# A change to a kernel

A Trainium2 kernel in Tile. Each change is traced through the code before it is run; then its result is given, and at the end why.

## The inputs

From the reference program:

~~~python
D_MODEL = 1024
BATCH = 1
SEQ = 256
DEPTH = 4
N_MIXERS = 3
N_META = 16
BLOCK = 128
FRONT_PAD = BLOCK - N_META
EPS = 1e-6
ROPE_THETA = 10000.0
A_HEADS = 16
A_KV = 4
A_HD = 64
A_WIN = 128
A_W = A_HEADS * A_HD
A_KVW = A_KV * A_HD
A_IN = A_W + 2 * A_KVW + A_W
B_HEADS = 8
B_DK = 128
B_DV = 256
B_CONV = 4
B_QK = B_HEADS * B_DK
B_W = B_HEADS * B_DV
B_SIZES = (B_QK, B_QK, B_W, B_HEADS, B_HEADS, B_W, B_W)
B_IN = sum(B_SIZES)
C_HEADS = 8
C_DK = 128
C_DV = 128
C_CHUNK = 64
C_K = C_HEADS * C_DK
C_W = C_HEADS * C_DV
C_SIZES = (C_K, C_K, C_W, C_W)
C_IN = sum(C_SIZES)
N_A = (DEPTH + 2) // 3
N_B = (DEPTH + 1) // 3
N_C = DEPTH // 3
DEPTH_2 = 2
HEAD_DIM = 64
N_HEADS_MOBA = 4
N_HEADS_FOX = 4
N_HEADS_MLA = 4
N_HEADS_DIL = 4
W_MOBA = N_HEADS_MOBA * HEAD_DIM
W_FOX = N_HEADS_FOX * HEAD_DIM
W_DIL = N_HEADS_DIL * HEAD_DIM
MOBA_BLOCK = 256
MOBA_TOPK = 3
MOBA_Q_CHUNK = 64
Q_BLOCK = 128
MLA_Q_RANK = 192
MLA_KV_RANK = 128
MLA_NOPE_DIM = 64
MLA_ROPE_DIM = 32
def setup_inputs(seed=0):
    out = dict(first_inputs(seed))
    for name, value in second_inputs(seed + 1).items():
        if name != "x":
            out[name + "_2"] = value
    return out
def setup_inputs(seed=0):
    import zlib
    import numpy as np
    out = dict(_drawn_inputs(seed))
    spreads = {}
    factors = {'a_q_gain': 4.284,
     'a_k_gain': 4.012,
     'a_sinks': 5.639,
     'b_conv_b': 3.737,
     'c_gamma': 8.0,
     'b_forget_2': 5.495,
     'g_mla_q_2': 8.0,
     'g_mla_kv_2': 7.887,
     'g_post_mix_2': 3.051,
     'g_pre_ffn_2': 2.691,
     'g_post_ffn_2': 3.953}
    for name, (base, spread) in spreads.items():
        noise = np.random.default_rng([zlib.crc32(name.encode()), seed]).standard_normal(out[name].shape)
        drawn = base * np.exp(spread * noise) if base else spread * noise
        out[name] = __import__('jax').numpy.asarray(drawn.astype(out[name].dtype))
    for name, factor in factors.items():
        out[name] = (out[name] * factor).astype(out[name].dtype)
    return out
~~~

## The kernel

This version passes the check below. Parts that the changes do not touch are left out, as marked.

~~~python
from contextlib import ExitStack
import numpy as np
import concourse.bass as bass
import concourse.tile as tile
from concourse import mybir
from concourse._compat import with_exitstack
F32 = mybir.dt.float32
F32R = mybir.dt.float32r
BF = mybir.dt.bfloat16
I32 = mybir.dt.int32
U8 = mybir.dt.uint8
AF = mybir.ActivationFunctionType
ALU = mybir.AluOpType
AX = mybir.AxisListType.X
P = 128
DM = 1024
KD = DM // P
NM = 16
S = 256
T = NM + S
EPS = 1e-6
NEG = -1e30
NFF = 22
LATE = 7
MT = "f"
D_LQ, D_LK, D_FG, D_FT = 1, 2, 3, 4
D_QT, D_VT, D_SC, D_ST, D_PT, D_VA, GAP, START = 1.5, 1.5, 2, 1, 3, 1.5, 4, 12
CH = (4, 0)
MORE = (3,)
HOLD = 3
BANKS = ("mm", "s", "mm", "s", "mm", "t", "g")
THETA = 10000.0
WB = 4
WR = 5
PB = {"mm": 3, "s": 2, "t": 1, "g": 1, "a": 1}
BLOCKS = ((0, 16), (16, 144), (144, 272))
MT = "fi"
def _tile_order():
    seq = []
    for i in range(4):
        if i in (0, 3):
            seq += [(f"a{i}", KD, 2)] * 10 + [(f"ao{i}", 4, 4)] * 4
        elif i == 1:
            seq += [("bg", KD, 1)] + [("b", KD, 2)] * 32 + [("bo", 14, 1)] * 8 + [("bo", 2, 8)]
        else:
            seq += [("c", KD, 2)] * 16 + [("co", 4, 4)] * 2 + [("co", 2, 8)] * 2
    for l in range(2):
        seq += [(f"i{l}", KD, 2)] * 5 + [(f"up{l}", 0, 0)] + [(f"i{l}", KD, 2)] * 5 + [(f"i{l}", KD, 1)]
        seq += [(f"o{l}", 6, 2)] * 4 + [(f"o{l}", 2, 8)] + [(f"f{l}", KD, 2)] * NFF
        seq += [(f"d{l}", 11, 1)] * 16
    return seq
UPC = 2 * 512 + 768
def _cols(kt, nt):
    return kt * nt * P if kt else UPC
def _wtotal():
    return sum(P * _cols(kt, nt) for _, kt, nt in _tile_order())
class Cols:
    def __init__(self):
        self.n = 0
        self.at = {}
        self.size = {}
    def add(self, name, n):
        self.at[name] = self.n
        self.size[name] = n
        self.n += n
        return self
SM = Cols()
for _n, _c in (("ng", 32), ("gpm", 16), ("gqm", 16), ("gpf", 16), ("gqf", 16), ("aqg", 2), ("akg", 2),
               ("sink", 32), ("convw", 64), ("convb", 16), ("gb", 1), ("hg", 16), ("gam", 32), ("og", 8),
               ("bf", 2), ("gq", 4), ("gkv", 2)):
    SM.add(_n, _c)
CS = Cols()
# ... lines 73 to 76 left out
CB = Cols()
# ... lines 78 to 82 left out
    def put(name, a):
        if name in CB.at:
            cb[:, CB.at[name]:CB.at[name] + a.shape[1]] = a
        else:
            c[:, CS.at[name]:CS.at[name] + a.shape[1]] = a
# ... lines 88 to 163 left out
def kernel_body(ctx: ExitStack, tc: tile.TileContext, xt: bass.AP, pos: bass.AP, small: bass.AP,
# ... lines 165 to 168 left out
    V = nc.vector
    G = nc.gpsimd
    PE = nc.tensor
    cp = ctx.enter_context(tc.tile_pool(name="cp", bufs=1))
    wp = ctx.enter_context(tc.tile_pool(name="wp", bufs=3))
    dp = ctx.enter_context(tc.tile_pool(name="dp", bufs=2, space=bass.MemoryType.DRAM))
    pmx = ctx.enter_context(tc.tile_pool(name="pmx", bufs=1, space=bass.MemoryType.PSUM))
    sm = cp.tile([P, SM.n], F32, name="sm")
    nc.sync.dma_start(sm, small)
    HT = cp.tile([P, KD, T], F32, name="HT")
    for k in range(0, KD, 2):
        nc.sync.dma_start(HT[:, k:k + 2, :], xt[:, k:k + 2, :])
    def smc(name, i, n=1):
        o = SM.at[name] + i
        return sm[:, o:o + n]
    ones = cp.tile([P, P], F32, name="ones")
    V.memset(ones, 1.0)
    mid = cp.tile([P, 4], F32, name="mid")
    G.memset(mid, 0.0)
    G.memset(mid[:, 1:2], 1.0)
    K = {}
    def load_consts(names, name):
        o, n = CS.at[names[0]], sum(CS.size[x] for x in names)
        t = cp.tile([P, n], F32, name=name)
        nc.sync.dma_start(t, cst[:, o:o + n])
        for x in names:
            assert CS.at[x] + CS.size[x] <= o + n
            K[x] = t[:, CS.at[x] - o:CS.at[x] - o + CS.size[x]]
    def load_masks(names, name):
        o, n = CB.at[names[0]], sum(CB.size[x] for x in names)
        t = cp.tile([P, n // 2], I32, name=name)
        nc.sync.dma_start(t, cstb[:, o // 2:(o + n) // 2])
        for x in names:
            K[x] = t.bitcast(BF)[:, CB.at[x] - o:CB.at[x] - o + CB.size[x]]
    def first_consts():
        if "ident" not in K:
            load_consts(("ident", "blk", "permH", "E", "cosA", "sinA", "sel0", "inv", "sgnH", "sgnM", "selM", "selN"),
                        "ce")
    def load_cmask():
        t = cp.tile([P, 2 * T], I32, name="cmask")
        nc.sync.dma_start(t, cstm)
        K["cmask"] = t.bitcast(U8)
    seq = order or _tile_order()
    state = {"i": 0, "off": 0, "n": 0}
    SUB = 8
    def POOL(tag, n):
        return tag[0] == "a" and n >= 3 or tag[0] == "i" and n >= 3 or tag[:2] == "up" or tag[0] == "f" and n == 2
    class Chunk:
        def __init__(self, kt, n):
            self.kt = kt
            self.parts = []
        def hi(self, b):
            return self.parts[b // SUB][0][:, (b % SUB) * P:(b % SUB + 1) * P]
        def lo(self, b):
            return self.parts[b // SUB][1][:, (b % SUB) * P:(b % SUB + 1) * P]
    def chunk(tag):
# ... lines 225 to 232 left out
        for c0 in range(0, n, SUB * P):
            c1 = min(n, c0 + SUB * P)
            raw = wp.tile([P, SUB * P], F32, name="wraw", bufs=WR)
# ... lines 236 to 238 left out
            hi = pool.tile([P, SUB * P], F32R, name=x + "hi", bufs=bufs)
            lo = pool.tile([P, SUB * P], F32R, name=x + "lo", bufs=bufs)
# ... lines 241 to 253 left out
    def mm3(ps, c, b, xh, xl, first, last):
        PE.matmul(ps, c.hi(b), xh, start=first, stop=False)
        PE.matmul(ps, c.hi(b), xl, start=False, stop=False)
        PE.matmul(ps, c.lo(b), xh, start=False, stop=last)
    early = []
    def proj(c, m, X, t0, t1, k0=0, tag=None):
        ps = mx(tag or (early.pop(0) if early else "mm"))
        for k in range(c.kt):
            mm3(ps[:, :t1 - t0], c, m * c.kt + k, X[0][:, k0 + k, t0:t1], X[1][:, k0 + k, t0:t1], k == 0,
                k == c.kt - 1)
        return ps[:, :t1 - t0]
    def halves(c, m, X, t0, t1, k0=0):
        ps = mx(early.pop(0) if early else "mm")
        for k in range(c.kt):
            mm3(ps[:, :t1 - t0], c, m * c.kt + k, X[0][:, k0 + k, t0:t1], X[1][:, k0 + k, t0:t1], k == 0,
                k == c.kt - 1)
            if k == c.kt // 2 - 1:
                yield
        yield ps[:, :t1 - t0]
    def mx(tag):
        return pmx.tile([P, 512], F32, name="p" + tag, bufs=PB[tag])
    NR = ((-0.703952253, 0.703952253 * 2.38924456), (-0.5 * (1 + 3.1e-7), 1.5 * (1 + 3.1e-7)))
    def rsqrt(y, t, q):
        V.tensor_scalar(y.bitcast(I32), q.bitcast(I32), -0.5, float(0x5F1FFFF9), op0=ALU.mult, op1=ALU.add)
        for c1, c2 in NR:
            V.tensor_mul(t, y, y)
            V.scalar_tensor_tensor(t, t, c1, q, op0=ALU.mult, op1=ALU.mult)
            ins = V.scalar_tensor_tensor(y, t, c2, y, op0=ALU.add, op1=ALU.mult)
        return ins.ins
    def token_sums(ps, col, src, cuts):
        for b, c0 in enumerate(cuts):
            for i, t in enumerate(src):
                PE.matmul(ps[:, col + b:col + b + 1], t[:, c0:c0 + P], ones[:, 0:1], start=i == 0,
                          stop=i == len(src) - 1)
    def spread(ps, r, col, cuts):
        done = 0
        for b, c0 in enumerate(cuts):
            PE.matmul(ps[:, done:c0 + P], r[:, col + b:col + b + 1].to_broadcast([P, P]),
                      K["ident"][:, done - c0:], start=True, stop=True)
            done = c0 + P
    CUT_T, CUT_S = (0, 128, 144), (0, 128)
    XH = cp.tile([P, KD, T], F32R, name="XH")
    XL = cp.tile([P, KD, T], F32R, name="XL")
    def mview(wk, n, w):
        return (wk.tile([P, n, w], F32R, name="MH", bufs=1), wk.tile([P, n, w], F32R, name="ML", bufs=1))
    def sum_squares(ps, k, src, wk, n, late=False, cuts=None):
        sq = wk.tile([P, n if late else T], F32, name="nsq", bufs=KD if late else 3)
        act(sq[:, :n], src, AF.Square)
        if late:
            acc["sq"] = acc["sq"] + [sq] if k else [sq]
            if k == KD - 1:
                for t in acc["sq"][1:LATE]:
                    G.tensor_tensor(acc["sq"][0], acc["sq"][0], t, op=ALU.add)
                token_sums(ps, 0, acc["sq"][:1] + acc["sq"][LATE:], CUT_S)
        elif k == 0:
            acc["t"] = wk.tile([P, T], F32, name="nsa", bufs=1)
            acc["first"] = sq
        elif k < KD - 1:
            G.tensor_tensor(acc["t"][:, :n], sq[:, :n], (acc["first"] if k == 1 else acc["t"])[:, :n], op=ALU.add)
        elif cuts:
# ... lines 314 to 317 left out
    def keep_warm(src, n):
        ps = mx("s")
        for _ in range(n):
            PE.matmul(ps[:, :P], ones, src[:, :P], start=True, stop=True)
    def sum_late(ps, k, src, wk):
        sq = wk.tile([P, S], F32, name="nsl", bufs=4)
        acc["last"] = act(sq, src, AF.Square).ins
        if k == 0:
            acc["t"] = wk.tile([P, S], F32, name="nsb", bufs=1)
            acc["first"] = sq
        elif k < 5:
            G.tensor_tensor(acc["t"], sq, acc["first"] if k == 1 else acc["t"], op=ALU.add)
        elif k < KD - 1:
            acc[k] = sq
        else:
# ... lines 333 to 336 left out
    ENG = {mybir.EngineType.DVE, mybir.EngineType.Activation}
    def norm_in(wk, g, gi, t0, upd=None, cuts=None):
# ... lines 339 to 341 left out
        def lo(k):
            acc["lo"] = V.scalar_tensor_tensor(XL[:, k, t0:], HT[:, k, t0:], smc(g, gi + k),
                                               XH[:, k, t0:].bitcast(F32), op0=ALU.mult, op1=ALU.subtract).ins
        with ExitStack() as es:
            if upd:
                es.enter_context(tc.manual_schedule(engines=ENG))
                upd[0]()
            for k in range(KD):
                if upd:
                    upd[1](k, G if k else V)
                    if k > 1:
                        lo(k - 2)
                act(XH[:, k, t0:], HT[:, k, t0:], AF.Copy, scale=smc(g, gi + k))
                if not upd:
                    lo(k)
                sum_squares(ps, k, HT[:, k, t0:], wk, n, bool(upd), cuts)
            if upd:
                lo(KD - 2)
                lo(KD - 1)
        if cuts:
            R = wk.tile([P, T], F32, name="R", bufs=1)
            rs = wk.tile([P, 3, len(cuts)], F32, name="rtok", bufs=1)
# ... lines 364 to 369 left out
        Vv = wk.tile([P, T], F32, name="Vv", bufs=1)
        V.tensor_scalar(Vv[:, t0:], ps, 1.0 / DM, EPS, op0=ALU.mult, op1=ALU.add)
        R = wk.tile([P, T], F32, name="R", bufs=1)
        tmp = wk.tile([P, T], F32, name="rt", bufs=1)
        rsqrt(R[:, t0:], tmp[:, t0:], Vv[:, t0:])
        return R, Vv
    def silu2(wk, dst, ps, R, name):
        n = ps.shape[1]
        zr = wk.tile([P, T], F32, name=name + "r", bufs=2)
        V.tensor_mul(zr[:, :n], ps, R)
        th = wk.tile([P, T], F32, name=name + "t", bufs=2)
        act(th[:, :n], zr[:, :n], AF.Tanh, scale=0.5)
        V.scalar_tensor_tensor(dst, th[:, :n], 1.0, zr[:, :n], op0=ALU.add, op1=ALU.mult)
    def split_scaled(M, k, sl, src, c):
        hi, lo = M[0][:, k, sl], M[1][:, k, sl]
        act(hi, src, AF.Copy, scale=c)
        V.scalar_tensor_tensor(lo, src, c, hi.bitcast(F32), op0=ALU.mult, op1=ALU.subtract)
    def layer_a(i, j):
# ... lines 388 to 390 left out
        with tc.tile_pool(name=f"A{i}", bufs=2, reuse_waits="tile") as wk:
            R, Vv = norm_in(wk, "ng", 8 * i, 0)
            eV = wk.tile([P, T], F32, name="eV", bufs=1)
            V.tensor_scalar(eV, Vv, EPS, None, op0=ALU.mult)
            OS = wk.tile([P, 8, T], F32, name="OS", bufs=1)
            early[:] = ["mm", "mm", "mm", "s", "s"]
            M = mview(wk, 8, T)
            sc = [0]
            for hf in range(2):
# ... lines 400 to 405 left out
                sq = wk.tile([P, T], F32, name="sq")
                act(sq, psk, AF.Square)
                kg = wk.tile([P, T], F32, name="kg", bufs=1)
# ... lines 409 to 411 left out
                qq = wk.tile([P, T], F32, name="qq", bufs=1)
                V.scalar_tensor_tensor(qq, pss[:, :T], 1.0 / 64, eV, op0=ALU.mult, op1=ALU.add)
                rk = wk.tile([P, T], F32, name="rk", bufs=1)
                tmp = wk.tile([P, T], F32, name="rt", bufs=1)
# ... lines 416 to 419 left out
                a = wk.tile([P, T], F32, name="ra")
                b = wk.tile([P, T], F32, name="rb")
                V.tensor_mul(a, kg, K["cosA"])
                V.tensor_mul(b, pr[:, :T], K["sinA"])
                kp = wk.tile([P, 2, T], F32, name="kp")
# ... lines 425 to 428 left out
                vr = wk.tile([P, T], F32, name="vr", bufs=1)
                V.tensor_mul(vr, psv, R)
                vt = wk.tile([P, 3, P], F32, name="vt")
# ... lines 432 to 436 left out
                qp = wk.tile([P, 4, T], F32, name="qp")
                qq = wk.tile([P, T], F32, name="qq8", bufs=1)
                for n in range(4):
# ... lines 440 to 442 left out
                    sq = wk.tile([P, T], F32, name="sq")
                    act(sq[:, q0:], psq, AF.Square)
                    qg = wk.tile([P, T], F32, name="qg")
# ... lines 446 to 452 left out
                    a = wk.tile([P, T], F32, name="ra")
                    b = wk.tile([P, T], F32, name="rb")
# ... lines 455 to 457 left out
                rq = wk.tile([P, T], F32, name="rq", bufs=1)
                tmp = wk.tile([P, T], F32, name="rt", bufs=1)
                rsqrt(rq[:8, q0:], tmp[:8, q0:], qq[:8, q0:])
                rqT = wk.tile([P, 3, 8], F32, name="rqT")
# ... lines 462 to 469 left out
                if not last:
# ... lines 471 to 474 left out
                    s3 = wk.tile([P, 8, NM], F32, name="s3", bufs=1)
# ... lines 476 to 479 left out
                    st = wk.tile([P, 4, 8], F32, name="st", bufs=1)
# ... lines 481 to 496 left out
                    pT0 = wk.tile([P, P], F32, name="pT0", bufs=1)
# ... lines 498 to 503 left out
                for bq in (1, 2):
                    qs = slice(*BLOCKS[bq])
                    k0, k1 = (0, 144) if bq == 1 else (16, 272)
                    nk = k1 - k0
                    kb = ((0, 16), (16, 144)) if bq == 1 else ((0, 128), (128, 256))
                    mk = K["A1"] if bq == 1 else K["A2"]
                    pT = wk.tile([P, 2, 2, 4, P], F32, name="pT", bufs=1)
                    for n in range(4):
                        ps = mx(("s", "s", "mm")[sc[0] % 3])
                        sc[0] += 1
                        sv = ps[:, :2 * nk].rearrange("p (h k) -> p h k", h=2)
                        PE.matmul(sv, qp[:, n, qs], kp[:, :, k0:k1], start=True, stop=False)
                        PE.matmul(sv, K["identb"], mk[:, None, :].to_broadcast([P, 2, nk]), start=False, stop=True)
                        st = wk.tile([P, 8], F32, name="sta", bufs=3)
# ... lines 518 to 525 left out
                        p_ = wk.tile([P, 2, 256], F32, name="p_", bufs=3)
# ... lines 527 to 546 left out
                    for x in range(2):
                        for y in range(2):
                            kk = NM if (bq == 1 and y == 0) else P
                            PE.matmul(po[64 * x:64 * x + 64, :], vt[:kk, bq - 1 + y, 64 * x:64 * x + 64],
                                      pT[:kk, y, x].rearrange("p n t -> p (n t)"), start=y == 0, stop=y == 1)
                    nc.scalar.copy(OS[:, 4 * hf:4 * hf + 4, qs], po.rearrange("p (h k) -> p h k", h=4))
            for n in range(8):
                if n % 2 == 0:
                    c = chunk(f"a{i}")
                psz = proj(c, n % 2, (XH, XL), q0, T)
                zs = wk.tile([P, T], F32, name="zs", bufs=4)
# ... lines 558 to 561 left out
    def by_parts(tag, parts, M, q0, q1, take):
        k0 = 0
        for x, (kt, nt) in enumerate(parts):
            for n in range(KD):
                if n % nt == 0:
                    c = chunk(tag)
                assert c.kt == kt
                take(x, n, proj(c, n % nt, M, q0, q1, k0))
                yield
            k0 += kt
    def add_out(q0):
        def take(x, n, ps):
            V.tensor_add(HT[:, n, q0:], HT[:, n, q0:], ps)
        return take
    def w_out(tag, parts, M, q0):
        for _ in by_parts(tag, parts, M, q0, T, add_out(q0)):
            pass
    def layer_b():
        with tc.tile_pool(name="B", bufs=2, reuse_waits="tile") as wk:
            R, _ = norm_in(wk, "ng", 8, 0, cuts=CUT_T)
            M = mview(wk, 16, T)
# ... lines 583 to 588 left out
            gt = wk.tile([P, T], F32, name="gt", bufs=1)
# ... lines 590 to 592 left out
            ab = wk.tile([P, T], F32, name="ab", bufs=1)
            V.tensor_scalar(ab[0:8], fx, -1.0, None, op0=ALU.mult)
            lf = wk.tile([P, T], F32, name="lf", bufs=1)
# ... lines 596 to 600 left out
            aa = wk.tile([P, T], F32, name="aa", bufs=1)
            zz = wk.tile([P, T], F32, name="zz", bufs=1)
# ... lines 603 to 606 left out
            mm_ = wk.tile([P, 2, T], F32, name="mm_", bufs=1)
# ... lines 608 to 612 left out
            dr = dp.tile([8, 2, T], F32, name="drb")
# ... lines 614 to 617 left out
            bT = wk.tile([P, 3, 8], F32, name="bT", bufs=1)
            nc.scalar.copy(bT[:NM, 0, :], pt[:NM, 0:8])
            nc.scalar.copy(bT[:, 1:3, :], pt[:, 8:24].rearrange("p (a b) -> p a b", a=2))
            SC = 0.25 * 128.0 ** -0.5
            for h in range(8):
                nb = wk.tile([P, 2, T], F32, name="nb")
                nc.gpsimd.dma_start(nb, dr[h:h + 1].to_broadcast([P, 2, T]))
                c0_ = wk.tile([P, T], F32, name="c0", bufs=1)
                c1_ = wk.tile([P, S], F32, name="c1", bufs=1)
                c2_ = wk.tile([P, P], F32, name="c2", bufs=1)
# ... lines 628 to 637 left out
                for n in range(2):
                    ps = proj(c, n, (XH, XL), 0, T)
                    raw = wk.tile([P, T + 3], F32, name="cv")
                    G.memset(raw[:, 0:3], 0.0)
                    V.tensor_mul(raw[:, 3:], ps, R)
                    ac = wk.tile([P, T], F32, name="ac", bufs=1)
# ... lines 644 to 648 left out
                    th = wk.tile([P, T], F32, name="th")
                    act(th, ac, AF.Tanh, scale=0.5)
                    r = wk.tile([P, T], F32, name=f"qk{n}")
# ... lines 652 to 655 left out
                vt = wk.tile([P, 3, 2, P], F32, name="vt")
                for n in range(2):
                    ps = proj(c, n, (XH, XL), 0, T)
                    vr = wk.tile([P, T], F32, name="vr", bufs=1)
# ... lines 660 to 673 left out
                def contract(ps, l0, l1, l2):
                    PE.matmul(ps[:, :T], l0, c0_[:NM], start=True, stop=False)
                    PE.matmul(ps[:, 16:T], l1, c1_, start=False, stop=False)
                    PE.matmul(ps[:, 144:T], l2, c2_, start=False, stop=True)
                cs = wk.tile([P, T], F32, name="cs", bufs=1)
# ... lines 679 to 685 left out
                dd = wk.tile([P, T], F32, name="dd", bufs=1)
# ... lines 687 to 691 left out
                n2 = wk.tile([P, 2, T], F32, name="n2")
                sq = wk.tile([P, 2, T], F32, name="sq", bufs=1)
                for n in range(2):
# ... lines 695 to 697 left out
                    og = wk.tile([P, T], F32, name="og")
# ... lines 699 to 706 left out
                rs = wk.tile([P, T], F32, name="rs", bufs=1)
                tmp = wk.tile([P, T], F32, name="rt", bufs=1)
                rsqrt(rs, tmp, dd)
                c = chunk("b")
                for n in range(2):
                    ps = proj(c, n, (XH, XL), 0, T)
                    zs = wk.tile([P, T], F32, name="zs")
# ... lines 714 to 718 left out
    def layer_c():
        with tc.tile_pool(name="C", bufs=2, reuse_waits="tile") as wk:
            R, _ = norm_in(wk, "ng", 16, 0, cuts=CUT_T)
            M = mview(wk, 8, T)
            early[:] = ["mm", "mm", "mm", "s", "s"]
            gm = smc("gam", 0, 32).rearrange("p (t g) -> p t g", g=4)
            lbt = wk.tile([P, 8, 8], F32, name="lbt", bufs=1)
# ... lines 726 to 736 left out
            cc = wk.tile([P, 3, 8], F32, name="cc", bufs=1)
# ... lines 738 to 742 left out
            def nxt():
                if tiles["n"] % 2 == 0:
                    tiles["c"] = chunk("c")
                tiles["n"] += 1
                yield from halves(tiles["c"], (tiles["n"] - 1) % 2, (XH, XL), 0, T)
                while late and late[0][0] <= tiles["n"]:
                    late.pop(0)[1]()
            def steps_of(use):
                def run():
                    for ps in nxt():
                        if ps is None:
                            yield
                        else:
                            use(ps)
                    yield
                return run
            def make(h):
                s = dict(h=h)
                def q_(ps):
                    s["q2"] = wk.tile([P, T], F32, name="q2", bufs=4)
                    silu2(wk, s["q2"], ps, R, "q")
                def f_(ps):
                    fr = wk.tile([P, T], F32, name="fr")
                    V.tensor_mul(fr, ps, R)
                    act(fr, fr, AF.Tanh, scale=0.5)
                    tot = wk.tile([P, T], F32, name="tot", bufs=4)
                    V.tensor_scalar(tot, fr, cc[:, 1, h:h + 1], cc[:, 0, h:h + 1], op0=ALU.mult, op1=ALU.add)
                    ks = wk.tile([P, T], F32, name="ks", bufs=4)
                    V.tensor_scalar(ks, fr, cc[:, 2, h:h + 1], cc[:, 1, h:h + 1], op0=ALU.mult, op1=ALU.add)
                    PT = wk.tile([P, 400], F32, name="PT", bufs=4)
                    G.memset(PT[:, 0:T], 0.0)
                    qp = wk.tile([P, T], F32, name="qp", bufs=4)
                    G.tensor_tensor(qp, s["q2"], tot, op=ALU.mult)
                    s.update(tv=tot, ks=ks, PT=PT, qp=qp)
                def v_(ps):
                    vr = wk.tile([P, T], F32, name="vr")
                    V.tensor_mul(vr, ps, R)
                    def turn():
                        vt = wk.tile([P, 3, P], F32, name="vt", bufs=4)
                        pt = mx("t")
                        for y, (s0, s1) in enumerate(BLOCKS):
                            PE.transpose(pt[:s1 - s0, y * P:(y + 1) * P], vr[:, s0:s1], K["ident"])
                        nc.scalar.copy(vt[:NM, 0, :], pt[:NM, :P])
                        nc.scalar.copy(vt[:, 1:3, :], pt[:, P:3 * P].rearrange("p (a b) -> p a b", a=2))
                        s["vt"] = vt
                    late.append((tiles["n"] + 2, turn))
                def z_(ps):
                    s["zs"] = wk.tile([P, T], F32, name="zs", bufs=4)
                    silu2(wk, s["zs"], ps, R, "z")
                return s, [steps_of(u) for u in (q_, f_, v_, z_)]
            def level(s, l):
# ... lines 794 to 815 left out
                tn = wk.tile([P, T // 2], F32, name=f"tn{l % 2}", bufs=4)
                V.tensor_tensor(tn[:, :nt], tvv[:, :, 0], tvv[:, :, 1], op=ALU.mult)
                s["tv"] = tn[:, 1:] if l == 4 else tn
            def finish(hs):
                def across(s):
                    ks, qp, PT = s["ks"], s["qp"], s["PT"]
                    qx = wk.tile([P, P], F32, name="qx")
# ... lines 823 to 828 left out
                    pm = wk.tile([P, T], F32, name="pm")
# ... lines 830 to 832 left out
                def values(s):
                    vt, PT, pm = s["vt"], s["PT"], s["pm"]
                    po = mx("a")
                    PE.matmul(po[:, :T], vt[:NM, 0], pm[:NM], start=True, stop=False)
                    PE.matmul(po[:, 16:T], vt[:, 1], PT[:, 144:400], start=False, stop=False)
                    PE.matmul(po[:, 144:T], vt[:, 2], PT[:, 16:144], start=False, stop=True)
                    sq = wk.tile([P, T], F32, name="sq")
                    act(sq, po[:, :T], AF.Square)
                    o2 = wk.tile([P, T], F32, name="o2", bufs=4)
                    act(o2, po[:, :T], AF.Copy, scale=smc("og", s["h"]))
                    G.tensor_tensor(o2, o2, s["zs"], op=ALU.mult)
                    s.update(sq=sq, o2=o2)
                def sums():
                    rs = wk.tile([P, 3, 6], F32, name="rs")
                    pss = mx("g")
                    for x, s in enumerate(hs):
                        token_sums(pss, 3 * x, (s["sq"],), CUT_T)
                    V.tensor_scalar(rs[:, 0], pss[:, :6], 1.0 / 512, EPS, op0=ALU.mult, op1=ALU.add)
                    rsqrt(rs[:, 1], rs[:, 2], rs[:, 0])
                    for x, s in enumerate(hs):
                        s["rs"] = (rs[:, 1], 3 * x)
                def out(s):
                    pr = mx("g")
                    spread(pr, *s["rs"], CUT_T)
                    V.tensor_mul(s["o2"], s["o2"], pr[:, :T])
                    split_scaled(M, s["h"], slice(0, T), s["o2"], 0.25)
# ... lines 859 to 864 left out
            def output():
                for x, _ in enumerate(by_parts("co", ((4, 4), (2, 8), (2, 8)), M, 0, T, add_out(0))):
                    if x < KD or x % 2:
                        yield
            outs = output()
# ... lines 870 to 895 left out
    for n in ("cosH", "sinH", "cosM", "cosK", "sinM"):
        rt[n] = cp.tile([P, S], F32, name=n)
    def rope_tables(wk):
        pi_ = wk.tile([P, S], I32, name="pi")
        nc.gpsimd.dma_start(pi_, pos.to_broadcast([P, S]))
        ang = wk.tile([P, S], F32, name="ang")
        G.tensor_copy(ang, pi_)
        G.tensor_scalar(ang, ang, K["inv"], None, op0=ALU.mult)
        ah = wk.tile([P, S], F32R, name="ah")
        G.tensor_copy(ah, ang)
        G.tensor_tensor(ang, ang, ah.bitcast(F32), op=ALU.subtract)
        tr = wk.tile([P, S], F32, name="tr")
        G.memset(tr, 0.0)
        pr = wk.tile([P, S], F32, name="pr")
        nf = wk.tile([P, S], F32, name="nf")
        MAGIC = 1.5 * 2.0 ** 23
        def frac(x):
            G.tensor_scalar(nf, x, MAGIC, -MAGIC, op0=ALU.add, op1=ALU.add)
            G.tensor_tensor(x, x, nf, op=ALU.subtract)
# ... lines 915 to 922 left out
        def fold(x):
            G.tensor_scalar(pr, x, 0.5, None, op0=ALU.is_gt)
            G.tensor_tensor(x, x, pr, op=ALU.subtract)
            G.tensor_scalar(pr, x, -0.5, None, op0=ALU.is_lt)
            G.tensor_tensor(x, x, pr, op=ALU.add)
            G.tensor_scalar(x, x, 0.49999994, -0.49999994, op0=ALU.min, op1=ALU.max)
# ... lines 929 to 934 left out
    def rope_finish():
        cs_, tr = rt["tmp"]
        tp = 6.2831850
        act(cs_, cs_, AF.Sin, scale=tp)
        act(tr, tr, AF.Sin, scale=tp)
        for x in range(4):
            xs = slice(32 * x, 32 * x + 32)
            G.tensor_copy(rt["cosH"][xs], cs_[0:32])
            G.tensor_scalar(rt["sinH"][xs], tr[0:32], K["sgnH"][0:32, x % 2:x % 2 + 1], None, op0=ALU.mult)
        G.tensor_scalar(rt["sinM"], tr, K["sgnM"], None, op0=ALU.mult)
        G.tensor_scalar(rt["cosK"], cs_, K["selM"], None, op0=ALU.mult)
        G.tensor_scalar(rt["cosM"], rt["cosK"], K["selN"], None, op0=ALU.add)
    Y = cp.tile([P, KD, S], F32, name="Y")
    RP = cp.tile([P, 3, 2], F32, name="RP")
    def post_norm(wk, tag, M, g, gi, down=False, step=None):
        pss = mx("a")[:, :S]
        if down:
            for n in range(KD):
                ps = mx("mm")[:, :S]
                for x in range(2):
# ... lines 955 to 961 left out
            def take(x, n, ps):
                if x == 0:
                    nc.scalar.copy(Y[:, n], ps)
                else:
                    V.tensor_add(Y[:, n], Y[:, n], ps)
                    sum_late(pss, n, Y[:, n], wk)
                step(x, n)
            for _ in by_parts(tag, ((6, 2), (2, 8)), M, 0, S, take):
                pass
        def begin():
            V.tensor_scalar(RP[:, 2], pss[:, :2], 1.0 / DM, EPS, op0=ALU.mult, op1=ALU.add)
            V.scalar_tensor_tensor(RP[:, 0], pss[:, 2:4], 1.0 / DM, RP[:, 2], op0=ALU.mult, op1=ALU.add)
            rsqrt(RP[:, 1], RP[:, 2], RP[:, 0])
            acc["rs"] = mx("g")[:, :S]
            spread(acc["rs"], RP[:, 1], 0, CUT_S)
        def tile_(k, eng):
            V.scalar_tensor_tensor(Y[:, k], Y[:, k], smc(g, gi + k), acc["rs"], op0=ALU.mult, op1=ALU.mult)
            eng.tensor_tensor(HT[:, k, NM:], HT[:, k, NM:], Y[:, k], op=ALU.add)
        return begin, tile_
    class Flow:
        def __init__(self, start):
            self.t = self.now = self.n = 0
            self.due = []
            self.start = start
            self.turn = 0
        def later(self, units, fn):
            self.n += 1
            self.due.append((max(self.now, self.start) + units, self.n, fn))
        def in_turn(self, units, gap, fn):
            at = max(max(self.now, self.start) + units, self.turn)
            self.turn = at + gap
            self.n += 1
            self.due.append((at, self.n, fn))
        def unit(self, w=1):
            self.t += w
            while self.due and min(self.due)[0] <= self.t:
                x = min(self.due)
                self.due.remove(x)
                self.now = x[0]
                x[2]()
            self.now = self.t
        def rest(self):
            while self.due:
                self.unit()
    def layer_mix(l, upd):
        tg = f"i{l}"
        X = (XH, XL)
        with tc.tile_pool(name=f"M{l}", bufs=2, reuse_waits="tile") as wk:
            acc["pool"] = wk
            Rf, _ = norm_in(wk, "gpm", 8 * l, NM, upd, CUT_S if upd else None)
            R = Rf[:, NM:]
            M = mview(wk, 8, S)
# ... lines 1014 to 1021 left out
            def tile_(use):
                if tiles["n"] % 2 == 0:
                    tiles["c"] = chunk(tg)
                tiles["n"] += 1
                for ps in halves(tiles["c"], (tiles["n"] - 1) % 2, X, NM, T):
                    if ps is not None:
                        use(ps)
                    yield 1
            def together(uses):
                cs = [chunk(tg) for _ in range(len(uses) // 2)]
                tiles["n"] = len(uses)
                ps = [mx(early.pop(0))[:, :S] for _ in uses]
                for k in range(KD):
                    for x in range(len(uses)):
                        mm3(ps[x], cs[x // 2], x % 2 * KD + k, X[0][:, k, NM:], X[1][:, k, NM:], k == 0, k == KD - 1)
                    yield len(uses) / 4
                for f, p in zip(uses, ps):
                    f(p)
            def W(name, w=S, bufs=2):
                return wk.tile([P, w], F32, name=name, bufs=bufs)
            def rope(src, cos, sin, perm, dst=None):
                pr = mx("g")
                PE.matmul(pr[:, :S], perm, src, start=True, stop=True)
                a, b = W("ra"), W("rb")
                V.tensor_mul(a, src, cos)
                V.tensor_mul(b, pr[:, :S], sin)
                if dst is not None:
                    V.tensor_add(dst, a, b)
                return a, b
            zc, zx, zk = (W(n, bufs=1) for n in ("zc", "zx", "zk"))
            lat = {}
            def lat_norm(name, parts, n):
                pss = mx("g")
                for y, (t, o, _) in enumerate(parts):
                    sq = W("sq")
                    act(sq, t, AF.Square)
                    PE.matmul(pss[:, :S], o, sq, start=y == 0, stop=y == len(parts) - 1)
                qv = W("qv", bufs=1)
                V.tensor_scalar(qv, pss[:, :S], 1.0 / n, EPS, op0=ALU.mult, op1=ALU.add)
                rs = W("rs", bufs=1)
                tmp = W("rtm")
                rsqrt(rs, tmp, qv)
                res = []
                for y, (t, _, g) in enumerate(parts):
                    u = W("lu")
                    V.scalar_tensor_tensor(u, t, g, rs, op0=ALU.mult, op1=ALU.mult)
                    hi = wk.tile([P, S], F32R, name=f"lh{n}{y}", bufs=1)
                    lo = wk.tile([P, S], F32R, name=f"ll{n}{y}", bufs=1)
                    nc.scalar.copy(hi, u)
                    V.tensor_sub(lo, u, hi.bitcast(F32))
                    res.append((hi, lo))
                lat[name] = res
            fc = wk.tile([P, S], F32, name="fc", bufs=1)
            nb = wk.tile([P, 4, S], F32, name="nb", bufs=1)
            cumT = wk.tile([P, 2, 4], F32, name="cumT", bufs=1)
            def gates():
                f4, e4 = W("lu")[96:100], W("rtm")[96:100]
                V.tensor_scalar(f4, zx[96:100], smc("bf", l)[96:100], None, op0=ALU.add)
                V.tensor_scalar(e4, f4, -1.0, None, op0=ALU.mult)
                V.tensor_tensor(e4, e4, f4, op=ALU.min)
                act(e4, e4, AF.Exp)
                act(e4, e4, AF.Ln, bias=1.0)
                V.scalar_tensor_tensor(f4, f4, 0.0, e4, op0=ALU.min, op1=ALU.subtract)
                V.memset(e4, 0.0)
                V.tensor_tensor_scan(fc[96:100], f4, e4, 0.0, op0=ALU.add, op1=ALU.add)
                V.tensor_scalar(f4, fc[96:100], -1.0, None, op0=ALU.mult)
                dr = dp.tile([4, S], F32, name="drf")
                nc.gpsimd.dma_start(dr, f4)
                for h in range(4):
                    nc.gpsimd.dma_start(nb[:, h], dr[h:h + 1].to_broadcast([P, S]))
            def gates_turn():
                pt = mx("t")
                for b in range(2):
                    PE.transpose(pt[:, 4 * b:4 * b + 4], fc[96:100, b * P:(b + 1) * P], K["ident"][96:100, 96:100])
                nc.scalar.copy(cumT, pt[:, :8].rearrange("p (a b) -> p a b", a=2))
            def latents(q_):
                uses = [lambda ps, t=t: V.tensor_mul(t, ps, R) for t in (zc, zx, zk)]
                yield from together(uses + [q_])
                fl.later(D_LQ, lambda: lat_norm("q", [(zc, ones, smc("gq", 2 * l)),
                                                      (zx, K["ones192"], smc("gq", 2 * l + 1))], 192))
                fl.later(D_LK, lambda: lat_norm("k", [(zk, ones, smc("gkv", l))], 128))
                fl.later(D_FG, gates)
                fl.later(D_FG + D_FT, gates_turn)
            def value(ps, scaled, then):
                vr = W("vr")
                if scaled:
                    V.tensor_mul(vr, ps, R)
                else:
                    nc.scalar.copy(vr, ps)
                def turn():
                    vt = wk.tile([P, 2, P], F32, name="vt", bufs=3)
                    pt = mx("t")
                    for y in range(2):
                        PE.transpose(pt[:, y * P:(y + 1) * P], vr[:, y * P:(y + 1) * P], K["ident"])
                    nc.scalar.copy(vt, pt[:, :S].rearrange("p (a b) -> p a b", a=2))
                    then(vt)
                fl.later(D_VT, turn)
            def attend(kind, mt, p, qf, vt):
                pts = [wk.tile([P, 2, S], F32, name="pT0"), wk.tile([P, 2, P], F32, name="pT1")]
                def scores(b):
# ... lines 1122 to 1131 left out
                    st = wk.tile([P, 6], F32, name="st", bufs=3)
                    nm, dn, rd = (st[:, 2 * x:2 * x + 2] for x in range(3))
                    if kind == "fox":
                        sb = wk.tile([P, 2, S], F32, name="sb", bufs=1)
# ... lines 1136 to 1142 left out
                    p_ = wk.tile([P, 2, S], F32, name="p_")
# ... lines 1144 to 1152 left out
                    for x in range(2):
                        V.tensor_scalar(p_[:, x, :nk], p_[:, x, :nk], rd[:, x:x + 1], None, op0=ALU.mult)
                    fl.later(D_PT, lambda: turn(b, p_))
                    if b == 0:
                        fl.later(D_ST, lambda: scores(1))
                def turn(b, p_):
                    pt = mx("t")
                    for y in range(b + 1):
                        for x in range(2):
                            PE.transpose(pt[:, (2 * y + x) * P:(2 * y + x + 1) * P], p_[:, x, y * P:(y + 1) * P],
                                         K["ident"])
                    ptv = pt.rearrange("p (y x t) -> p y x t", y=2, x=2)
                    nc.scalar.copy(pts[0][:, :, b * P:(b + 1) * P], ptv[:, 0])
                    if b == 1:
                        nc.scalar.copy(pts[1], ptv[:, 1])
                        fl.later(D_VA, values)
                def values():
                    po = mx("a")
                    for x in range(2):
                        xs = slice(64 * x, 64 * x + 64)
                        PE.matmul(po[xs, :S], vt[:, 0, xs], pts[0][:, x], start=True, stop=False)
                    for x in range(2):
                        xs = slice(64 * x, 64 * x + 64)
                        PE.matmul(po[xs, P:S], vt[:, 1, xs], pts[1][:, x], start=False, stop=True)
                    hi, lo = M[0][:, mt, :], M[1][:, mt, :]
                    nc.scalar.copy(hi, po[:, :S])
                    V.tensor_sub(lo, po[:, :S], hi.bitcast(F32))
                return lambda: scores(0)
            def heads(kind, base, p):
                d = {}
                def q_(ps):
                    qr = W("qr")
                    V.scalar_tensor_tensor(qr, ps, 0.125, R, op0=ALU.mult, op1=ALU.mult)
                    if kind == "fox":
                        d["q"] = qr
                        return
                    d["q"] = W("q_", bufs=3)
                    fl.later(D_QT, lambda: rope(qr, rt["cosH"], rt["sinH"], K["permH"], d["q"]))
                def k_(ps):
                    kp = wk.tile([P, 2, S], F32, name="kp")
                    d["k"] = kp
                    G.memset(kp[64:128, 0, :], 0.0)
                    G.memset(kp[0:64, 1, :], 0.0)
                    if kind == "fox":
                        for x in range(2):
                            xs = slice(64 * x, 64 * x + 64)
                            V.tensor_mul(kp[xs, x, :], ps[xs], R[xs])
                        return
                    kr_ = W("krr")
                    V.tensor_mul(kr_, ps, R)
                    def turn():
                        a, b = rope(kr_, rt["cosH"], rt["sinH"], K["permH"])
                        for x in range(2):
                            xs = slice(64 * x, 64 * x + 64)
                            V.tensor_add(kp[xs, x, :], a[xs], b[xs])
                    fl.later(D_QT, turn)
                def qf(sv, b, nk):
                    PE.matmul(sv, d["q"][:, b * P:(b + 1) * P], d["k"][:, :, :nk], start=True, stop=False)
                if kind == "dil" and p == 0:
                    yield from latents(q_)
                else:
                    yield from tile_(q_)
                yield from tile_(k_)
                yield from tile_(lambda ps: value(ps, True, lambda vt: fl.in_turn(
                    D_SC, GAP, attend(kind, base + p, p, qf, vt))))
            def latent():
                kr = W("kr", bufs=1)
                rope(zx, rt["cosK"], rt["sinM"], K["permM"], kr)
                cu = chunk(f"up{l}")
                SCM = 96.0 ** -0.5
                ql, kl = Y[:, 0:4], Y[:, 4:8]
                cq, ck = lat["q"], lat["k"]
                for h in range(4):
                    ps = mx("mm")[:, :S]
                    for k in range(2):
                        mm3(ps, cu, 4 * k + h, cq[k][0], cq[k][1], k == 0, k == 1)
                    qs = W("qr")
                    act(qs, ps, AF.Copy, scale=SCM)
                    fl.later(D_QT, lambda qs=qs, h=h: rope(qs, rt["cosM"], rt["sinM"], K["permM"], ql[:, h]))
                    yield 0.5
                for h in range(4):
                    ps = mx("mm")[:, :S]
                    mm3(ps, cu, 8 + h, ck[0][0], ck[0][1], True, True)
                    V.tensor_add(kl[:, h], ps, kr)
                    yield 0.25
                for p in range(2):
                    ps = mx("mm")[:, :S]
                    mm3(ps, cu, 12 + p, ck[0][0], ck[0][1], True, True)
                    def qf(sv, b, nk, p=p):
                        for x in range(2):
                            PE.matmul(sv[:, x], ql[:, 2 * p + x, b * P:(b + 1) * P], kl[:, 2 * p + x, :nk], start=x == 0,
                                      stop=False)
                    value(ps, False, lambda vt, p=p, qf=qf: fl.in_turn(D_SC, GAP, attend("mla", 2 + p, p, qf, vt)))
                    yield 0.25
            def units():
                for p in range(2):
                    yield from heads("dil", 0, p)
                more = heads("fox", 4, 0)
                for _ in range(2):
                    yield next(more)
                yield from latent()
                yield from more
                yield from heads("fox", 4, 1)
                for p in range(2):
                    yield from heads("moba", 6, p)
            with tc.manual_schedule(engines={mybir.EngineType.PE}):
                for w in units():
                    fl.unit(w)
                def step(x, n):
                    if x == 0:
                        fl.unit(1.5)
                    if n == KD - 1:
                        fl.rest()
                return post_norm(wk, f"o{l}", M, "gqm", 8 * l, step=step)
    def layer_ffn(l, upd):
        X = (XH, XL)
        with tc.tile_pool(name=f"F{l}", bufs=2, reuse_waits="tile") as wk:
            acc["pool"] = wk
            Rf, _ = norm_in(wk, "gpf", 8 * l, NM, upd, CUT_S)
            R = Rf[:, NM:]
            M = mview(wk, NFF, S)
            for n in range(NFF):
# ... lines 1275 to 1277 left out
                gs = wk.tile([P, S], F32, name="gs")
# ... lines 1279 to 1282 left out
            return post_norm(wk, f"d{l}", M, "gqf", 8 * l, down=True)
    upd = None
    for st in stages:
        if st == 0:
            layer_a(0, 0)
        elif st == "r":
            first_consts()
            with tc.tile_pool(name="rope", bufs=1) as rp:
                rope_tables(rp)
                rope_finish()
        elif st == 1:
            with tc.tile_pool(name="rope", bufs=1, reuse_waits="tile") as rp:
# ... lines 1295 to 1302 left out
        elif st in (4, 6):
            upd = layer_mix((st - 4) // 2, upd)
        elif st in (5, 7):
            upd = layer_ffn((st - 5) // 2, upd)
    if upd:
        with tc.manual_schedule(engines=ENG):
            upd[0]()
            for k in range(KD):
                upd[1](k, V if k % 2 else G)
                nc.sync.dma_start(out[:, k, :], HT[:, k, T - out.shape[2]:])
    else:
        nc.sync.dma_start(out, HT[:, :, T - out.shape[2]:])
def _lay_out(a):
    f = {k: np.ascontiguousarray(v) for k, v in a.items()}
    r = np.arange
    def tiles(w, cols, nt):
        w = w[:, cols] if cols is not None else w
        k, n = w.shape
        kt, ntt = k // P, n // P
        w = w.reshape(kt, P, ntt, P)
        res = []
        for c in range(0, ntt, nt):
            res.append(np.ascontiguousarray(w[:, :, c:c + nt].transpose(1, 2, 0, 3)).reshape(-1))
        return res
    def by_parts(w, cut):
        res, k = [], 0
        for kt, nt in cut:
            res += tiles(w[k * P:(k + kt) * P], None, nt)
            k += kt
        return res
# ... lines 1333 to 1365 left out
    for l in range(2):
# ... lines 1367 to 1382 left out
        wk = f["w_mla_kv_up_2"][l].reshape(P, 4, 128)
# ... lines 1384 to 1390 left out
        parts[f"f{l}"] = tiles(gu.reshape(DM, 2 * NFF * P), None, 2)
        d = f["w_down_2"][l].reshape(2, 11, P, KD, P)
        parts[f"d{l}"] = [np.ascontiguousarray(d[x, :, :, n].transpose(1, 0, 2)).reshape(-1)
                          for n in range(KD) for x in range(2)]
    use = {k: 0 for k in parts}
    flat = []
# ... lines 1397 to 1399 left out
    wts = np.concatenate(flat)
    xt = np.concatenate([f["meta"], f["x"][0]], 0).T.reshape(KD, P, T).transpose(1, 0, 2)
    s = np.zeros((P, SM.n), np.float32)
    def put(name, v):
        s[:, SM.at[name]:SM.at[name] + v.shape[1]] = v
    def feat(v):
        return v.reshape(-1, P).T
# ... lines 1407 to 1421 left out
    put("hg", feat(f["b_h_gain"][0]))
    put("gam", f["c_gamma"].reshape(4, KD, P).transpose(2, 1, 0).reshape(P, 32))
    put("og", feat(f["c_o_gain"][0]))
    bf = np.zeros((P, 2), np.float32)
# ... lines 1426 to 1435 left out
_OUT_SHAPE = (P, KD, S)
def kernel(**inputs):
# ... lines 1438 to 1444 left out
    for name in ("xt", "pos", "small", "cst", "cstb", "cstm", "wts"):
        a = np.ascontiguousarray(laid[name])
        arrays[f"in_{name}_dram"] = a
        args.append(nc.dram_tensor(f"in_{name}_dram", a.shape, _mybir.dt.from_np(a.dtype), kind="ExternalInput").ap())
    args.append(nc.dram_tensor("out_0_dram", _OUT_SHAPE, _mybir.dt.float32, kind="ExternalOutput").ap())
# ... lines 1450 to 1455 left out
~~~

## The check

Each version is built for the chip and then run in the instruction-level simulator with its race detector on. The run must end, and the outputs must be finite and agree with the reference within bounds. A version can fail by a data race, a semaphore race, a deadlock, NaN or inf, wrong values, a read of memory that it has not written, or a refusal by the build. The simulator fills memory that was never written with NaN and refuses most reads of bytes that still belong to an earlier tile. Tile gives a tile its slot at its first write; tiles of one tag take their slots in the order in which the code first writes them, while other ready work may be reordered; a deadlock over slots is found when the kernel is built.

## Change 1, to the kernel above

~~~diff
--- before.py
+++ after.py
@@ -35,6 +35,7 @@
 PB = {"mm": 3, "s": 2, "t": 1, "g": 1, "a": 1}
 BLOCKS = ((0, 16), (16, 144), (144, 272))
 MT = "fi"
+GAP = 5
 def _tile_order():
     seq = []
     for i in range(4):
~~~

### Trace

1. The diff has one hunk: `GAP = 5` is added after `MT = "fi"`, so the module value goes from 4 (set in the `D_LQ` block) to 5. No tile, bank, shape or index is named. The only printed readers are the two `fl.in_turn(D_SC, GAP, ...)` calls in `layer_mix`, which set when each head pair's `scores(0)` is traced.

2. Mechanics. `in_turn` computes `at = max(max(self.now, self.start) + units, self.turn)` and then `self.turn = at + gap`. Due functions run inside `fl.unit(w)`, under `tc.manual_schedule(engines={mybir.EngineType.PE})`, so tensor-engine order is the traced order. A later `scores` therefore lengthens the life of its operands: `kp` (2 slots), `vt` (3), and for fox the query itself. For fox, `d["q"] = qr`, and `qr = W("qr")` has `bufs=2`.

3. First trips. `together` has four uses and 8 yields of 1, giving t=8. Each `tile_` adds 2. The dil 0 value is used at 11 and that of dil 1 at 17. The construction of `fl` is left out. With start 12, dil 0 turns at 13.5 and scores at 15.5, so turn becomes 19.5 (GAP 4) or 20.5 (GAP 5). With start 0, it scores at 14.5 and turn becomes 18.5 or 19.5. Dil 1 turns at 18.5 and asks for 20.5, which it gets in all four cases. The unseen start does not matter between these two values. Turn is then 24.5 or 25.5.

4. Middle trips. The fox 0 query is used at 19, taking a `qr` slot, and t=20. `latent` adds 4×0.5 + 4×0.25 + 2×0.25 and ends at 23.5. The mla 0 value is used at 23 and turns at 24.5, asking for 26.5: granted under both gaps. Turn is then 30.5 or 31.5. Mla 1 turns at 24.75 and scores at 30.5 or 31.5; turn is then 34.5 or 36.5. The fox 0 value is used at 26.5 and turns at 28, so fox 0 scores at 34.5 or 36.5. Its `scores(1)` follows by `D_ST`=1, at 35.5 or 37.5.

5. Does `vt` run short? The fox 1 value turns at 34 and is the sixth `vt`. Mla 0's `values` ran at 32, so mla 1, fox 0 and fox 1 fill exactly three slots. That much fits, and `kp` at this point holds fox 0 and fox 1, two of two.

6. Does `qr` run short? The four latent `qr` tiles are released by their ropes at 21.5 to 23. The fox 1 query is used at 28.5 and takes the second slot. Fox 0 and fox 1 now hold both. The moba 0 query tile takes t from 33.5 to 34.5, then `q_` runs at now=34.5, writing a new `qr` and queuing `rope(qr, ...)` at 34.5+1.5=36.

7. GAP 4: fox 0's `scores(1)`, the last reader of its query, is traced at 35.5, ahead of the rope at 36. The slot comes free before the tensor engine reaches the rope.

8. GAP 5: the unit to 35.5 runs mla 1's second turn. The unit to 36.5 (the first half of moba 0's key tile) runs due items in order: 36 the rope, then 36.5 fox 0's `scores(0)`. `scores(1)` is at 37.5. In `rope`, `PE.matmul(pr[:, :S], perm, src, ...)` reads moba 0's `qr`. That tile is written only once a slot is free. One slot is held until `scores(1)` of fox 0, the other by fox 1, whose `scores(0)` is at max(36, 41.5)=41.5. Both releasing matmuls stand behind the rope on the tensor engine.

9. Could another order break the cycle? The body of `scores` is partly left out, but its query matmul is the printed `qf`, `PE.matmul(sv, d["q"][:, b * P:(b + 1) * P], ...)`, called for each `b`, so the b=1 read belongs to `scores(1)`. Other engines may be reordered, yet none of them can free a `qr` that a queued matmul has still to read. The Trainium skill's PSUM page says matmuls start and complete in program order, so the rope cannot be overtaken on the chip either.

10. Forecast: the write of moba 0's `qr` waits for fox 0's last query matmul, which waits behind the rope, which waits for that write. The cycle follows from the traced order on every schedule, in the first mix layer, and should be found while slots are assigned at build time. No competing value fault or race was found ahead of it.

Verdict before the run: it deadlocks (chance of passing: 4 in 100).

### Result

The version deadlocked.

~~~text
DeadlockException: Deadlock detected!
Tile kp_10763 (needed by I-10764, InstMemset from kernel.py::1195) is waiting for a slot of tag 'kp' (without tag= or offset=, a tile's tag is its name) of pool 'M0' (bufs=2); all of that tag's slots are held by kp_10428, kp_10580.
Tile tb_10780 (needed by I-10781, InstTensorScalarPtr from kernel.py::1140) is waiting for a slot of tag 'tb' (without tag= or offset=, a tile's tag is its name) of pool 'M0' (bufs=2); all of that tag's slots are held by tb_10738, tb_10741.
Tile qr_10691 (needed by I-10692, InstTensorScalarPtr from kernel.py::1186) is waiting for a slot of tag 'qr' (without tag= or offset=, a tile's tag is its name) of pool 'M0' (bufs=2); all of that tag's slots are held by qr_10215, qr_10542.
Tile whi_10968 (needed by I-10970, InstTensorCopy from kernel.py::245) is waiting for a slot of tag 'whi' (without tag= or offset=, a tile's tag is its name) of pool 'wp' (bufs=4); all of that tag's slots are held by whi_10703, whi_10709, whi_10834, whi_10840.
Tile wraw_11181 (needed by I-11182, InstDMACopy from kernel.py::237) is waiting for a slot of tag 'wraw' (without tag= or offset=, a tile's tag is its name) of pool 'wp' (bufs=5); all of that tag's slots are held by wraw_10966, wraw_11019, wraw_11025, wraw_11107, wraw_11113.
If the tiles on a line above must be live at the same time, raise bufs= for their tag or give some of them another tag.
  line 1451, in kernel: with _tile.TileContext(nc, schedule_with_timeline_sim=True) as tc:
~~~

## Trying a fix

Steps 6 to 8: `qr_10691` waits while `qr_10215` and `qr_10542`, likely fox queries, fill two slots. Both printed `qr` sites need `bufs=3`. `GAP = 5` also puts fox 1's `values` at 47, after output projection reads `M` at 45.5; 1.5 flow units must precede it.

~~~diff
--- before.py
+++ after.py
@@ -1183,5 +1183,5 @@
                 d = {}
                 def q_(ps):
-                    qr = W("qr")
+                    qr = W("qr", bufs=3)
                     V.scalar_tensor_tensor(qr, ps, 0.125, R, op0=ALU.mult, op1=ALU.mult)
                     if kind == "fox":
@@ -1228,5 +1228,5 @@
                     for k in range(2):
                         mm3(ps, cu, 4 * k + h, cq[k][0], cq[k][1], k == 0, k == 1)
-                    qs = W("qr")
+                    qs = W("qr", bufs=3)
                     act(qs, ps, AF.Copy, scale=SCM)
                     fl.later(D_QT, lambda qs=qs, h=h: rope(qs, rt["cosM"], rt["sinM"], K["permM"], ql[:, h]))
@@ -1260,4 +1260,5 @@
                 for w in units():
                     fl.unit(w)
+                fl.unit(1.5)
                 def step(x, n):
                     if x == 0:
~~~

The third slot serves moba 0 while both fox queries live; moba 1 reuses a released one. The extra unit reaches 47, so `M` tile 5 is written before its first read. By count, `kp` stays within two slots and `vt` within three, and moba 1 finishes at 57, before the second projection part. The slot adds 1 KiB per partition, which likely fits. Left-out score lines and bank choices remain the main risk. Chance of passing: 86 in 100.

The patched version passed the check.

The run confirms that the patched version passes with `GAP = 5` kept; it was not run on a chip. The patch cures the cycle. No run tested `fl.unit(1.5)` alone, so the early read of `M` rests on the count. The try's count for `kp` is not exact: moba 0's `kp` is traced at 36.5, while fox 0's is still read at 37.5, so three overlap in the traced order. The new tile's first write waits for that read, and by count this makes no cycle. The constant fits this gap; advancing the flow until `M` is written would be the sturdier place.

## Why change 1 failed

A tile's slot comes free only after its last reader. If for every slot of the tag that reader stands behind the new tile's own reader on an engine kept in traced order, no schedule exists. The rule comes from `manual_schedule` on PE and the message's slot counts. Before the change, fox 0's last query matmul at 35.5 preceded the rope. By count, the smaller gap also put fox 1's `values` at 44, ahead of the projection that reads `M`.

On a chip. The build stops while the instructions are being ordered, so no program exists and nothing reaches a chip.

The trace in hindsight. The forecast of a deadlock was right, with the true cause. Step 8 decided it, and its times hold on a recount, as do those for GAP 4 in steps 4 and 7.

Step 3 rested on the left-out construction of `fl` and tried starts 0 and 12 only. Step 9 inferred the query matmul of the partly left-out `scores` from `qf`. The result bears out the tag and its two holders. Step 5 had `kp` at two of two; its wait is no separate cycle, since the tensor engine first reads moba 0's `kp` in moba 0's own `scores`, traced after 37.5.

The trace stopped at the cycle. Carried on, the same count puts fox 1's `values` at 47, behind the first projection. No run showed that fault by itself, and the patched version guards against it.

To carry over. When a change delays traced work on an engine whose order is fixed, recount for each tag whether the last reader of at least one of the tiles that hold its slots still comes before the first instruction on that engine that depends, directly or through other engines, on the next tile that needs a slot. Then carry the count on to the first reader of each delayed result.
